# A change to a kernel

A Trainium2 kernel in Tile for eight cores. Each change is traced through the code before it is run; then its result is given, and at the end why.

## The inputs

From the reference program:

~~~python
D_MODEL = 1024
BATCH = 1
SEQ = 1024
DEPTH = 1
MEM_LEN = 256
CONV_CH = D_MODEL
CONV_K = 31
DIFF_HEADS = D_MODEL // 128
DIFF_HEAD_DIM = 64
DIFF_V_DIM = 2 * DIFF_HEAD_DIM
DIFF_WIDTH = DIFF_HEADS * DIFF_V_DIM
X_HEADS = 4
X_HEAD_DIM = D_MODEL // X_HEADS
X_WIDTH = X_HEADS * X_HEAD_DIM
N_BRANCH = 3
Q_BLOCK = 128
IN_SIZES = (
    2 * CONV_CH,
    CONV_CH,
    DIFF_WIDTH,
    DIFF_WIDTH,
    DIFF_WIDTH,
    DIFF_WIDTH,
    X_WIDTH,
    X_WIDTH,
    N_BRANCH * D_MODEL,
)
IN_COLS = sum(IN_SIZES)
IN_SPLITS = tuple(int(c) for c in np.cumsum(IN_SIZES)[:-1])
kernel_name = "hybrid_conformer_diffattn_memxattn_gated"
_drawn_inputs = setup_float32
def setup_float32(seed: int = 0) -> dict:
    key = jax.random.key(0)
    ks = jax.random.split(key, 24)
    f32 = jnp.float32
    L, D = DEPTH, D_MODEL
    def nrm(k, shape, scale):
        return jax.random.normal(k, shape, f32) * scale
    def gain(k, shape):
        return 1.0 + 0.05 * jax.random.normal(k, shape, f32)
    return {
        "x": jax.random.normal(ks[0], (BATCH, SEQ, D), f32),
        "mem": jax.random.normal(ks[1], (BATCH, MEM_LEN, D), f32),
        "norm_g": gain(ks[2], (L, D)),
        "mem_norm_g": gain(ks[3], (L, D)),
        "w_in": nrm(ks[4], (L, D, IN_COLS), D ** -0.5),
        "conv_dw": nrm(ks[5], (L, CONV_K, CONV_CH), CONV_K ** -0.5),
        "conv_dw_b": nrm(ks[6], (L, CONV_CH), 0.02),
        "conv_ln_g": gain(ks[7], (L, CONV_CH)),
        "conv_ln_b": nrm(ks[8], (L, CONV_CH), 0.02),
        "w_conv_proj": nrm(ks[9], (L, CONV_CH, D), CONV_CH ** -0.5),
        "diff_qn_g": gain(ks[10], (L, DIFF_HEAD_DIM)),
        "diff_kn_g": gain(ks[11], (L, DIFF_HEAD_DIM)),
        "lambda_q1": nrm(ks[12], (L, DIFF_HEAD_DIM), 0.1),
        "lambda_k1": nrm(ks[13], (L, DIFF_HEAD_DIM), 0.1),
        "lambda_q2": nrm(ks[14], (L, DIFF_HEAD_DIM), 0.1),
        "lambda_k2": nrm(ks[15], (L, DIFF_HEAD_DIM), 0.1),
        "diff_subln_g": gain(ks[16], (L, DIFF_V_DIM)),
        "w_diff_proj": nrm(ks[17], (L, DIFF_WIDTH, D), DIFF_WIDTH ** -0.5),
        "w_mem_kv": nrm(ks[18], (L, D, 2 * X_WIDTH), D ** -0.5),
        "x_qn_g": gain(ks[19], (L, X_HEAD_DIM)),
        "x_kn_g": gain(ks[20], (L, X_HEAD_DIM)),
        "w_x_proj": nrm(ks[21], (L, X_WIDTH, D), X_WIDTH ** -0.5),
        "w_out": nrm(ks[22], (L, D, D), D ** -0.5),
    }
def setup_float32(seed=0):
    import zlib
    import numpy as np
    out = dict(_drawn_inputs(seed))
    spreads = {}
    factors = {'mem_norm_g': 8.0,
     'conv_dw_b': 7.5,
     'conv_ln_g': 15.86,
     'conv_ln_b': 41.654,
     'diff_qn_g': 4.55,
     'diff_kn_g': 4.884,
     'lambda_q1': 3.276,
     'lambda_q2': 200.0,
     'diff_subln_g': 13.503,
     'x_qn_g': 8.0,
     'x_kn_g': 8.0}
    for name, (base, spread) in spreads.items():
        noise = np.random.default_rng([zlib.crc32(name.encode()), seed]).standard_normal(out[name].shape)
        drawn = base * np.exp(spread * noise) if base else spread * noise
        out[name] = __import__('jax').numpy.asarray(drawn.astype(out[name].dtype))
    for name, factor in factors.items():
        out[name] = (out[name] * factor).astype(out[name].dtype)
    return out
def setup_inputs():
    return {k: jnp.asarray(v).astype(jnp.bfloat16) for k, v in setup_float32(0).items()}
~~~

## The kernel

This version passes the check below.

~~~python
import numpy as np
import concourse.bass as bass
from concourse import mybir
BF = mybir.dt.bfloat16
F32 = mybir.dt.float32
H16 = mybir.dt.float16
AF = mybir.ActivationFunctionType
OP = mybir.AluOpType
AX = mybir.AxisListType
G8 = ("core_a", "core_b", "hbm")
GROUPS = [list(range(8))]
SET_N = "natural_log_exp_and_others"
SET_S = "silu_and_others"
def input_shard_spec():
    return {
        "conv_dw": (None, None, G8),
        "conv_dw_b": (None, G8),
    }
def kernel(tc, ins, outs):
    nc = tc.nc
    out = outs[0]
    ds = bass.ds
    slopes = nc.inline_tensor(
        np.repeat((2.0 ** -np.arange(1, 9)).astype(np.float32)[:, None], 128, 1), name="slopes"
    )
    with (
        tc.sbuf_pool(name="persist", bufs=1) as P,
        tc.sbuf_pool(name="work", bufs=2) as W,
        tc.psum_pool(name="psum", bufs=1) as PS,
        tc.manual_schedule(),
    ):
        def mm(dt=F32):
            return PS.tile([128, 512] if dt == F32 else [128, 1024], dt, name="mm", tag="mm", bufs=3)
        def big(dt=F32):
            return PS.tile([128, 1024] if dt == F32 else [128, 2048], dt, name="s", tag="s", bufs=2)
        pid = nc.sync.partition_id()
        hoff = (pid // 2) * 256
        c128 = pid * 128
        pe_half = nc.tensor.partition_id() % 2
        hT = P.tile([128, 2, 8, 8, 64], H16, name="hT", tag="hT")
        cin = P.tile([128, 8, 2, 128], BF, name="cin")
        xin = P.tile([128, 8, 2, 64], BF, name="xin")
        din = P.tile([128, 8, 128], BF, name="din")
        xo = P.tile([128, 1024], BF, name="xo")
        xrows = ins["x"][0].rearrange("(h t) f -> h t f", h=2)
        for h in range(2):
            nc.sync.dma_start(out=xo[64 * h:64 * h + 64], in_=xrows[h, ds(pid * 64, 64)])
        memn = P.tile([128, 2, 1024], BF, name="memn", tag="e4", bufs=2)
        nc.sync.dma_start(out=memn[:], in_=ins["mem"][0].rearrange("(b p) f -> p b f", p=128))
        win = ins["w_in"][0].rearrange("(k p) c -> p k c", p=128)
        wkv = ins["w_mem_kv"][0].rearrange("(k p) c -> p k c", p=128)
        def load_w(name, src, width=128):
            t = P.tile([128, 8, width], BF, name=name, tag=f"w{width}", bufs=7 if width == 128 else 4)
            nc.sync.dma_start(out=t[:], in_=src)
            return t
        wxk = load_w("wxk", wkv[:, :, ds(hoff, 256)], 256)
        wxv = load_w("wxv", wkv[:, :, ds(1024 + hoff, 256)], 256)
        wb = load_w("wb", win[:, :, ds(1024 + c128, 128)])
        slope = P.tile([128, 1], F32, name="slope")
        nc.sync.dma_start(out=slope[:], in_=slopes[ds(pid, 1), :].rearrange("a p -> p a"))
        ident = P.tile([128, 128], BF, name="ident")
        nc.gpsimd.memset(ident[:], 1.0)
        nc.gpsimd.affine_select(out=ident[:], in_=ident[:], compare_op=OP.is_equal, fill=0.0, base=0,
                                pattern=[[-1, 128]], channel_multiplier=1)
        idh = P.tile([128, 128], H16, name="idh")
        nc.gpsimd.tensor_copy(idh[:], ident[:])
        eps6 = P.tile([128, 1], F32, name="eps6")
        nc.gpsimd.memset(eps6[:], 1e-6)
        eps5 = P.tile([128, 1], F32, name="eps5")
        nc.gpsimd.memset(eps5[:], 1e-5)
        vec = P.tile([128, 72], F32, name="vec")
        cols = {}
        def col(key):
            return vec[:, cols[key][0]:cols[key][0] + cols[key][1]]
        def vrows(specs, base):
            n = sum(k for _, _, k, _ in specs)
            t = P.tile([n, 128], BF, name=f"vr{base}")
            r0 = 0
            for eng, key, k, srcs in specs:
                w = 128 // len(srcs)
                for j, src in enumerate(srcs):
                    eng.dma_start(out=t[r0:r0 + k, w * j:w * j + w], in_=src)
                cols[key] = (base + r0, k)
                r0 += k
            return t, n
        def vk(key):
            return [ins[key][0].rearrange("(k p) -> k p", p=128)]
        vrA, nA = vrows([(nc.scalar, "norm_g", 8, vk("norm_g")), (nc.scalar, "mem_norm_g", 8, vk("mem_norm_g")),
                         (nc.scalar, "x_kn_g", 2, vk("x_kn_g"))], 0)
        nc.scalar.preload_act_table_set(SET_N)
        vrB, nB = vrows([(nc.scalar, "conv_dw", 31, [ins["conv_dw"][0]]), (nc.scalar, "conv_dw_b", 1, vk("conv_dw_b")),
                         (nc.gpsimd, "conv_ln_g", 8, vk("conv_ln_g")), (nc.gpsimd, "conv_ln_b", 8, vk("conv_ln_b")),
                         (nc.gpsimd, "x_qn_g", 2, vk("x_qn_g")), (nc.gpsimd, "diff_subln_g", 1, vk("diff_subln_g")),
                         (nc.gpsimd, "diff_qn_g", 1, [ins["diff_qn_g"][:]] * 2),
                         (nc.gpsimd, "diff_kn_g", 1, [ins["diff_kn_g"][:]] * 2)], nA)
        o256 = P.tile([128, 128], BF, name="o256")
        nc.gpsimd.memset(o256[:], 1.0 / 256)
        ng, mg, xkg = col("norm_g"), col("mem_norm_g"), col("x_kn_g")
        def rstd(dst, src, scale, eps):
            nc.scalar.activation(dst, src, AF.Ln, bias=eps[:], scale=scale)
            nc.scalar.activation(dst, dst, AF.Exp, scale=-0.5)
        with tc.collective(
            replica_groups=GROUPS,
            shared_outs=[hT[:], cin[:], xin[:], din[:]],
            sems=6,
            stream="main",
        ) as cc:
            sems = list(cc.sems)
            def bcast(dst, src, cc=cc, sems=sems, **pat):
                s = sems.pop(0)
                inc = cc.remote_dma_broadcast_einops(dst, src, remote_sem=s, **pat)
                cc.wait_inc(s, inc, acquire=[dst])
            pv = mm(BF)
            nc.tensor.transpose(pv[:, 0:nA], vrA[:], ident[0:nA, 0:nA])
            nc.vector.tensor_copy(vec[:, 0:nA], pv[:, 0:nA])
            junk = P.tile([128, 1024], BF, name="junk", tag="vn")
            ss = P.tile([128, 1], F32, name="ss")
            xh = P.tile([128, 1024], H16, name="xh", tag="xh")
            hs = P.tile([128, 2, 8, 64], H16, name="hs", tag="hs")
            nc.vector.tensor_tensor_reduce(junk[:], xo[:], xo[:], 1.0, 0.0, OP.mult, OP.add, ss[:])
            rstd(ss[:], ss[:], 1.0 / 1024, eps6)
            nc.vector.tensor_scalar(xh[:], xo[:], ss[:], None, OP.mult)
            ph = mm(H16)
            for k in range(8):
                nc.tensor.transpose(ph[:, k * 128:(k + 1) * 128], xh[:, k * 128:(k + 1) * 128], idh[:])
            phv = ph[:].rearrange("p (k h t) -> p k h t", k=8, h=2)
            for h in range(2):
                nc.vector.tensor_tensor(hs[:, h], phv[:, :, h], ng.unsqueeze(2).broadcast_to([128, 8, 64]), OP.mult)
                bcast(hT[:, h], hs[:, h], repeat="R p k t -> S p R k t")
            hown = P.tile([128, 8, 2, 64], H16, name="hown")
            for h in range(2):
                nc.gpsimd.tensor_copy(hown[:, :, h], hs[:, h])
            hown = hown[:].rearrange("p k h t -> p k (h t)")
            wa = P.tile([128, 8, 128], BF, name="wa", tag="w128", bufs=7)
            nc.vector.memset(wa[:, 0, 0:1], 0.0)
            nc.sync.dma_start(out=wa[:], in_=win[:, :, ds(c128, 128)])
            wcg = load_w("wcg", win[:, :, ds(2048 + c128, 128)])
            wdg = load_w("wdg", win[:, :, ds(6144 + c128, 128)])
            wxg = load_w("wxg", win[:, :, ds(8192 + hoff, 256)], 256)
            wq = load_w("wq", win[:, :, ds(3072 + c128, 128)])
            wk = load_w("wk", win[:, :, ds(4096 + c128, 128)])
            wv = load_w("wv", win[:, :, ds(5120 + c128, 128)])
            wxq = load_w("wxq", win[:, :, ds(7168 + hoff, 256)], 256)
            def load_big(src, n, tag="wbig", bufs=6):
                t = P.tile([128, 8, 512], BF, name="wbig", tag=tag, bufs=bufs)
                nc.sync.dma_start(out=t[:], in_=src[:, :, n * 512:(n + 1) * 512])
                return t
            wm = [[load_big(win[:, :, 9216 + 1024 * i:10240 + 1024 * i], n) for n in range(2)] for i in range(3)]
            wov = ins["w_out"][0].rearrange("(k p) c -> p k c", p=128)
            wp = {}
            for key in ("w_x_proj", "w_conv_proj"):
                for n in range(2):
                    wp[key, n] = load_big(ins[key][0].rearrange("(k p) c -> p k c", p=128), n)
            wo = [load_w(f"wo{n}", wov[:, :, n * 256:(n + 1) * 256], 256) for n in range(4)]
            mh = P.tile([128, 2, 1024], H16, name="mh", tag="e4", bufs=2)
            mT = P.tile([128, 8, 256], H16, name="mT", tag="e4", bufs=2)
            mss = P.tile([128, 2], F32, name="mss")
            junk2 = P.tile([128, 1024], BF, name="junk2", tag="kT")
            for b in range(2):
                nc.scalar.activation(junk2[:], memn[:, b], AF.Square, accum_out=mss[:, b:b + 1])
            rstd(mss[:], mss[:], 1.0 / 1024, eps6)
            pm = big(H16)
            for b in range(2):
                nc.vector.tensor_scalar(mh[:, b], memn[:, b], mss[:, b:b + 1], None, OP.mult)
            for k in range(8):
                for b in range(2):
                    nc.tensor.transpose(pm[:, k * 256 + b * 128:k * 256 + (b + 1) * 128],
                                        mh[:, b, k * 128:(k + 1) * 128], idh[:])
            for k in range(8):
                src = pm[:, k * 256:(k + 1) * 256]
                if k % 2:
                    nc.vector.tensor_scalar(mT[:, k], src, mg[:, k:k + 1], None, OP.mult)
                else:
                    nc.scalar.activation(mT[:, k], src, AF.Copy, scale=mg[:, k:k + 1])
            def norm256(pss, n, gcol, dst):
                pn = mm()
                for d in range(2):
                    sq = W.tile([128, 512], BF, name="sq")
                    nc.scalar.activation(sq[:, :n], pss[d], AF.Square)
                    nc.tensor.matmul(pn[:, :n], lhsT=o256[:], rhs=sq[:, :n], start=d == 0, stop=d == 1)
                rr = W.tile([128, 512], F32, name="rr")
                rstd(rr[:, :n], pn[:, :n], 1.0, eps6)
                for d in range(2):
                    nc.vector.scalar_tensor_tensor(dst[:, d], pss[d], gcol[:, d:d + 1], rr[:, :n], OP.mult, OP.mult)
            xkT = P.tile([128, 2, 256], H16, name="xkT")
            xvn = P.tile([128, 2, 256], BF, name="xvn")
            xkr = W.tile([128, 512], F32, name="xkr", tag="sb")
            def mem_k():
                pk = mm()
                for d in range(2):
                    for k in range(8):
                        nc.tensor.matmul(pk[:, d * 256:(d + 1) * 256], lhsT=wxk[:, k, d * 128:(d + 1) * 128],
                                         rhs=mT[:, k], start=k == 0, stop=k == 7)
                nc.vector.tensor_copy(xkr[:], pk[:])
            def mem_v():
                pvv = mm()
                for b in range(2):
                    for k in range(8):
                        nc.tensor.matmul(pvv[:, b * 256:(b + 1) * 256], lhsT=mT[:, k, b * 128:(b + 1) * 128],
                                         rhs=wxv[:, k], start=k == 0, stop=k == 7)
                nc.vector.tensor_copy(xvn[:].rearrange("p a b -> p (a b)"), pvv[:])
            pv2 = mm(BF)
            nc.tensor.transpose(pv2[:, 0:nB], vrB[:], ident[0:nB, 0:nB])
            nc.vector.tensor_copy(vec[:, nA:nA + nB], pv2[:, 0:nB])
            cb, lng, lnb, kg = col("conv_dw_b"), col("conv_ln_g"), col("conv_ln_b"), col("diff_kn_g")
            xqg = P.tile([128, 2], F32, name="xqg")
            sg, qg = P.tile([128, 1], F32, name="sg"), P.tile([128, 1], F32, name="qg")
            dwb = P.tile([128, 31], F32, name="dwb")
            cb2 = P.tile([128, 2], F32, name="cb2")
            for rr_ in range(2):
                for cc_ in range(2):
                    nc.vector.tensor_copy(cb2[64 * cc_:64 * cc_ + 64, rr_:rr_ + 1], cb[64 * rr_:64 * rr_ + 64, :])
            nc.vector.tensor_scalar(dwb[:], col("conv_dw"), 0.5, None, OP.mult)
            nc.vector.tensor_scalar(qg[:], col("diff_qn_g"), -0.125, None, OP.mult)
            nc.vector.tensor_scalar(xqg[:], col("x_qn_g"), 1.0 / 16, None, OP.mult)
            nc.vector.tensor_scalar(sg[:], col("diff_subln_g"), 0.8, None, OP.mult)
            u = P.tile([128, 30 + 1024], BF, name="u")
            nc.gpsimd.memset(u[:, 0:30], 0.0)
            bo = P.tile([128, 128], BF, name="bo")
            nc.gpsimd.memset(bo[:], 0.0)
            nc.gpsimd.memset(bo[0:64, 0:64], 1.0 / 64)
            nc.gpsimd.memset(bo[64:128, 64:128], 1.0 / 64)
            o128 = P.tile([128, 128], BF, name="o128")
            nc.gpsimd.memset(o128[:], 1.0 / 128)
            o1k = P.tile([128, 128], BF, name="o1k")
            nc.gpsimd.memset(o1k[:], 1.0 / 1024)
            qz = P.tile([128, 2, 1024], H16, name="qz", tag="qz")
            nc.gpsimd.memset(qz[64:128, 0], 0.0)
            nc.gpsimd.memset(qz[0:64, 1], 0.0)
            lam4 = P.tile([128, 4, 64], BF, name="lam4")
            for i, nm in enumerate(("lambda_q1", "lambda_k1", "lambda_q2", "lambda_k2")):
                nc.gpsimd.dma_start(out=lam4[:, i], in_=ins[nm][0].partition_broadcast(128))
            diagw = P.tile([128, 32, 128], BF, name="diagw", tag="diagw")
            for k in range(31):
                nc.gpsimd.tensor_scalar(diagw[:, k], ident[:], dwb[:, k:k + 1], 1.0, OP.mult, OP.mult)
            biasT = P.tile([128, 1024], F32, name="biasT")
            nc.gpsimd.iota(biasT[:], pattern=[[-1, 1024]], base=896, channel_multiplier=1,
                           allow_small_or_imprecise_dtypes=True)
            nc.gpsimd.tensor_scalar(biasT[:], biasT[:], slope[:], 0.0, OP.mult, OP.add)
            nc.gpsimd.affine_select(out=biasT[:], in_=biasT[:], compare_op=OP.is_ge, fill=1e30, base=896,
                                    pattern=[[-1, 1024]], channel_multiplier=1)
            for n in range(2):
                wp["w_diff_proj", n] = load_big(ins["w_diff_proj"][0].rearrange("(k p) c -> p k c", p=128), n,
                                                *((("diagw", 1),) if n == 0 else ((),))[0])
            def proj(w, h, ps):
                for k in range(8):
                    nc.tensor.matmul(ps, lhsT=w[:, k], rhs=hT[:, h, :, k, :], start=k == 0, stop=k == 7)
                return ps
            nc.scalar.preload_act_table_set(SET_S)
            cpk = P.tile([128, 8, 2, 128], BF, name="cpk")
            cpv = cpk[:].rearrange("p s c (h t) -> p s c h t", h=2)
            dgs = P.tile([128, 1024], BF, name="dgs")
            xgs = P.tile([128, 2, 512], BF, name="xgs")
            ths = []
            for h in range(2):
                ps = proj(wb, h, mm()[:])
                th = W.tile([128, 512], BF, name="th", tag="g", bufs=2)
                nc.scalar.activation(th[:], ps, AF.Tanh, scale=0.5)
                ths.append(th)
                (mem_k, mem_v)[h]()
            for h in range(2):
                ps = proj(wa, h, mm()[:])
                nc.vector.scalar_tensor_tensor(u[:, 30 + h * 512:30 + (h + 1) * 512], ths[h][:], 1.0, ps, OP.add, OP.mult)
            for h in range(2):
                ps = proj(wcg, h, mm()[:])
                nc.scalar.activation(cpv[:, :, 1, h, :], ps.rearrange("p (s t) -> p s t", s=8), AF.Silu)
            for h in range(2):
                ps = proj(wdg, h, mm()[:])
                nc.scalar.activation(dgs[:, h * 512:(h + 1) * 512], ps, AF.Silu)
            def xproj(w, d, ps, k0=0, k1=8):
                for k in range(k0, k1):
                    nc.tensor.matmul(ps, lhsT=w[:, k, d * 128:(d + 1) * 128],
                                     rhs=hT[:, ds(pe_half, 1), :, k, :].rearrange("p a r t -> p (a r) t"),
                                     start=k == 0, stop=k == 7)
                return ps
            for d in range(2):
                ps = xproj(wxg, d, mm()[:])
                nc.scalar.activation(xgs[:, d], ps, AF.Silu)
            nc.scalar.preload_act_table_set(SET_N)
            pc = [big() for _ in range(2)]
            for k in range(31):
                for hc in range(2):
                    for ht in range(2):
                        ch, tp = slice(64 * hc, 64 * hc + 64), slice(64 * ht, 64 * ht + 64)
                        nc.tensor.matmul(pc[hc][tp, 0:512], lhsT=diagw[ch, k, ch],
                                         rhs=u[ch, ht * 512 + k:ht * 512 + k + 512],
                                         start=k == 0, stop=k == 30)
            for hc in range(2):
                for ht in range(2):
                    ch, tp = slice(64 * hc, 64 * hc + 64), slice(64 * ht, 64 * ht + 64)
                    src = pc[hc][tp, 0:512].rearrange("p (s t) -> p s t", s=8)
                    if hc == 0:
                        nc.scalar.activation(cpv[ch, :, 0, ht, :], src, AF.Identity, bias=cb2[tp, hc:hc + 1])
                    else:
                        nc.vector.tensor_scalar(cpv[ch, :, 0, ht, :], src, cb2[tp, hc:hc + 1], None, OP.add)
            bcast(cin[:], cpk[:], rearrange="R p S c t -> S p R c t")
            lj = P.tile([128, 64], F32, name="lj")
            ld = P.tile([128, 2], F32, name="ld")
            for i in range(2):
                nc.vector.tensor_tensor_reduce(lj[:], lam4[:, 2 * i], lam4[:, 2 * i + 1], 1.0, 0.0, OP.mult, OP.add,
                                               ld[:, i:i + 1])
            nc.scalar.activation(ld[:], ld[:], AF.Exp)
            nlam = P.tile([128, 1], F32, name="nlam")
            nc.vector.tensor_tensor(nlam[:], ld[:, 1:2], ld[:, 0:1], OP.subtract)
            nc.vector.tensor_scalar(nlam[:], nlam[:], -0.2, None, OP.add)
            kT = P.tile([128, 1024], H16, name="kT", tag="kT")
            vn = P.tile([128, 8, 128], BF, name="vn", tag="vn")
            sqs = {}
            def qk_a(w, h, ps):
                proj(w, h, ps)
                sq = W.tile([128, 512], BF, name="sq")
                nc.scalar.activation(sq[:], ps, AF.Square)
                return sq
            def qk_b(isq, h, ps, sq):
                sl = slice(h * 512, (h + 1) * 512)
                pn = PS.tile([128, 512], F32, name="po", tag="po", bufs=1)
                nc.tensor.matmul(pn[:], lhsT=bo[:], rhs=sq[:], start=True, stop=True)
                rr = W.tile([128, 512], F32, name="rr")
                rstd(rr[:], pn[:], 1.0, eps6)
                if isq:
                    for m in range(2):
                        p = slice(64 * m, 64 * m + 64)
                        nc.vector.scalar_tensor_tensor(qz[p, m, sl], ps[p, :], qg[p, :], rr[p, :], OP.mult, OP.mult)
                else:
                    nc.vector.scalar_tensor_tensor(kT[:, sl], ps, kg, rr[:], OP.mult, OP.mult)
            def v_a(hv):
                ps = proj(wv, hv, mm()[:])
                vt = W.tile([128, 512], BF, name="sq")
                nc.scalar.activation(vt[:], ps, AF.Copy)
                return vt
            def v_b(hv, vt):
                pt = mm(BF)
                for b in range(4):
                    nc.tensor.transpose(pt[:, b * 128:(b + 1) * 128], vt[:, b * 128:(b + 1) * 128], ident[:])
                nc.vector.tensor_copy(vn[:, 4 * hv:4 * hv + 4].rearrange("p a b -> p (a b)"), pt[:, 0:512])
            todo = [(wq, True, 0, lambda: big()[:, 0:512]), (wk, False, 0, lambda: big()[:, 0:512]),
                    (wq, True, 1, lambda: mm()[:]), (wk, False, 1, lambda: mm()[:])]
            prev = None
            for w, isq, h, alloc in todo:
                ps = alloc()
                sq = qk_a(w, h, ps)
                if prev:
                    qk_b(*prev)
                prev = (isq, h, ps, sq)
            vt0 = v_a(0)
            qk_b(*prev)
            vt1 = v_a(1)
            v_b(0, vt0)
            xqT = P.tile([128, 2, 512], H16, name="xqT", tag="xqT")
            xqp = {}
            def xq_part(d):
                xqp[d] = xproj(wxq, d, mm()[:])
                if d == 1:
                    norm256([xqp[0], xqp[1]], 512, xqg, xqT)
            xact = P.tile([128, 8, 2, 64], BF, name="xact", tag="hs")
            pT = P.tile([128, 2, 512], BF, name="pT", tag="pT")
            mst = {}
            def mem_S(b2):
                ps = mm()
                mx = W.tile([128, 2], F32, name="mx")
                l = W.tile([128, 2], F32, name="l")
                r = W.tile([128, 2], F32, name="r")
                pe = W.tile([128, 2, 256], BF, name="pe")
                pd = W.tile([128, 2, 128], BF, name="pd")
                for bb in range(2):
                    b = 2 * b2 + bb
                    for d in range(2):
                        nc.tensor.matmul(ps[:, bb * 256:(bb + 1) * 256], lhsT=xqT[:, d, b * 128:(b + 1) * 128],
                                         rhs=xkT[:, d], start=d == 0, stop=d == 1)
                nc.vector.tensor_reduce(mx[:], ps[:].rearrange("p (a b) -> p a b", a=2), AX.X, OP.max, negate=True)
                for bb in range(2):
                    nc.scalar.activation(pe[:, bb], ps[:, bb * 256:(bb + 1) * 256], AF.Exp,
                                         bias=mx[:, bb:bb + 1], accum_out=l[:, bb:bb + 1])
                nc.vector.reciprocal(r[:], l[:])
                for bb in range(2):
                    nc.vector.tensor_scalar(pd[:, bb], ident[:], r[:, bb:bb + 1], None, OP.mult)
                mst[b2] = (pe, pd)
            def mem_P(b2):
                pe, pd = mst[b2]
                pt = mm()
                for bb in range(2):
                    for kb in range(2):
                        nc.tensor.matmul(pt[:, kb * 256 + bb * 128:kb * 256 + (bb + 1) * 128],
                                         lhsT=pe[:, bb, kb * 128:(kb + 1) * 128], rhs=pd[:, bb],
                                         start=True, stop=True)
                nc.scalar.activation(pT[:, :, b2 * 256:(b2 + 1) * 256],
                                     pt[:].rearrange("p (a b) -> p a b", a=2), AF.Copy)
            def mem_V():
                for d in range(2):
                    ps = mm()
                    for kb in range(2):
                        nc.tensor.matmul(ps[:], lhsT=xvn[:, kb, d * 128:(d + 1) * 128], rhs=pT[:, kb],
                                         start=kb == 0, stop=kb == 1)
                    nc.vector.tensor_tensor(xact[:, :, d, :], ps[:].rearrange("p (s t) -> p s t", s=8),
                                            xgs[:, d].rearrange("p (s t) -> p s t", s=8), OP.mult)
                bcast(xin[:], xact[:], rearrange="R p S d t -> S p R d t")
                x_gather()
            mraw = P.tile([128, 3, 1024], BF, name="mraw")
            mps = {}
            def merge(i, n, part, on_act):
                if part == 0:
                    mps[i, n] = mm()
                ps = mps[i, n]
                for k in range(4 * part, 4 * part + 4):
                    nc.tensor.matmul(ps[:], lhsT=hown[:, k], rhs=wm[i][n][:, k], start=k == 0, stop=k == 7)
                if part == 0:
                    return
                dst = mraw[:, i, n * 512:(n + 1) * 512]
                if on_act:
                    nc.scalar.activation(dst, ps[:], AF.Copy)
                else:
                    nc.vector.tensor_copy(dst, ps[:])
            c1 = P.tile([128, 8, 128], F32, name="c1", tag="e4", bufs=2)
            cq = P.tile([128, 8, 128], BF, name="cq", tag="xh")
            lst = P.tile([128, 3, 128], F32, name="lst")
            def ln_a():
                nc.scalar.activation(cq[:], cin[:, :, 0], AF.Square)
            def ln_b():
                ps = mm()
                for r in range(8):
                    nc.tensor.matmul(ps[:, 0:128], lhsT=o1k[:], rhs=cin[:, r, 0], start=r == 0, stop=r == 7)
                for r in range(8):
                    nc.tensor.matmul(ps[:, 128:256], lhsT=o1k[:], rhs=cq[:, r], start=r == 0, stop=r == 7)
                nc.vector.tensor_copy(lst[:, 0], ps[:, 0:128])
                nc.vector.tensor_tensor(lst[:, 1], lst[:, 0], lst[:, 0], OP.mult)
                nc.vector.tensor_tensor(lst[:, 1], ps[:, 128:256], lst[:, 1], OP.subtract)
                nc.vector.tensor_scalar(lst[:, 1], lst[:, 1], 0.0, None, OP.max)
                rstd(lst[:, 1], lst[:, 1], 1.0, eps5)
                g = nc.gpsimd
                g.tensor_tensor(c1[:], cin[:, :, 0], lst[:, 0:1].broadcast_to([128, 8, 128]), OP.subtract)
                g.tensor_tensor(c1[:], c1[:], lst[:, 1:2].broadcast_to([128, 8, 128]), OP.mult)
                g.tensor_tensor(c1[:], c1[:], lng.unsqueeze(2).broadcast_to([128, 8, 128]), OP.mult)
                g.tensor_tensor(c1[:], c1[:], lnb.unsqueeze(2).broadcast_to([128, 8, 128]), OP.add)
            dact = P.tile([128, 8, 2, 64], BF, name="dact")
            ops_ = [None]
            st = {}
            def att_S(i):
                nk = 128 * (i + 1)
                pss = []
                for m in range(2):
                    ps = big()
                    for c in range(0, nk, 512):
                        n = min(512, nk - c)
                        nc.tensor.matmul(ps[:, c:c + n], lhsT=qz[:, m, i * 128:(i + 1) * 128], rhs=kT[:, c:c + n],
                                         start=True, stop=True)
                    pss.append(ps)
                st[i] = [pss]
            def att_X(i):
                nk = 128 * (i + 1)
                mn = W.tile([128, 2], F32, name="mn")
                l = W.tile([128, 2], F32, name="al")
                pm = []
                for m in range(2):
                    ps = st[i][0][m]
                    sb = W.tile([128, 1024], F32, name="sb", tag="sb")
                    nc.vector.tensor_tensor_reduce(sb[:, :nk], ps[:, :nk], biasT[:, 1024 - nk:], 1.0, 3e38,
                                                   OP.add, OP.min, mn[:, m:m + 1])
                    pb = W.tile([128, 1024], BF, name=f"pb{m}")
                    nc.scalar.activation(pb[:, :nk], sb[:, :nk], AF.Exp, scale=-1.0, bias=mn[:, m:m + 1],
                                         accum_out=l[:, m:m + 1])
                    pm.append(pb)
                st[i] = [pm, l]
            def att_B(i):
                nk = 128 * (i + 1)
                pm, l = st[i]
                r = W.tile([128, 2], F32, name="ar")
                nc.vector.reciprocal(r[:], l[:])
                nc.vector.tensor_tensor(r[:, 1:2], r[:, 1:2], nlam[:], OP.mult)
                a = W.tile([128, 1024], BF, name="t2")
                nc.vector.tensor_scalar(a[:, :nk], pm[1][:, :nk], r[:, 1:2], None, OP.mult)
                nc.vector.scalar_tensor_tensor(a[:, :nk], pm[0][:, :nk], r[:, 0:1], a[:, :nk], OP.mult, OP.add)
                st[i].append(a)
            def att_C(i):
                a = st[i][2]
                pt = mm(BF)
                for j in range(i + 1):
                    nc.tensor.transpose(pt[:, j * 128:(j + 1) * 128], a[:, j * 128:(j + 1) * 128], ident[:])
                aT = W.tile([128, 8, 128], BF, name="aT")
                nc.scalar.activation(aT[:, :i + 1], pt[:, :128 * (i + 1)].rearrange("p (j q) -> p j q", q=128), AF.Copy)
                st[i].append(aT)
            def att_D(i):
                aT = st[i][3]
                if i % 4 == 0:
                    ops_[0] = PS.tile([128, 512], F32, name="po", tag="po", bufs=1)
                po = ops_[0]
                for j in range(i + 1):
                    nc.tensor.matmul(po[:, (i % 4) * 128:(i % 4 + 1) * 128], lhsT=vn[:, j], rhs=aT[:, j],
                                     start=j == 0, stop=j == i)
            def att_N(h):
                sl = slice(h * 512, (h + 1) * 512)
                po = ops_[0]
                sq = W.tile([128, 512], BF, name="sq")
                nc.scalar.activation(sq[:], po[:], AF.Square)
                pn = mm()
                nc.tensor.matmul(pn[:], lhsT=o128[:], rhs=sq[:], start=True, stop=True)
                rr = W.tile([128, 512], F32, name="rr")
                rstd(rr[:], pn[:], 1.0, eps6)
                oT = W.tile([128, 512], BF, name="oT", tag="g", bufs=2)
                nc.vector.scalar_tensor_tensor(oT[:], po[:], sg[:], rr[:], OP.mult, OP.mult)
                nc.vector.tensor_tensor(dact[:, :, h, :], oT[:].rearrange("p (s t) -> p s t", s=8),
                                        dgs[:, sl].rearrange("p (s t) -> p s t", s=8), OP.mult)
                if h == 1:
                    bcast(din[:], dact[:].rearrange("p s h t -> p s (h t)"), rearrange="R p S t -> S p R t")
            cact = P.tile([128, 8, 128], BF, name="cact", tag="xqT")
            xiv = P.tile([128, 8, 128], BF, name="xiv", tag="pT")
            acts = {"w_conv_proj": cact, "w_x_proj": xiv, "w_diff_proj": din}
            pps = {}
            def x_gather():
                for h in range(2):
                    nc.gpsimd.tensor_copy(
                        xiv[:].rearrange("p (j d) (h t) -> p j d h t", d=2, h=2)[:, :, :, h],
                        xin[:].rearrange("p (j h) d t -> p j h d t", h=2)[:, :, h])
            ya = P.tile([128, 2, 512], F32, name="ya", tag="e4", bufs=2)
            yt = P.tile([128, 2, 512], F32, name="yt", tag="yt")
            def pproj(key, n, part):
                if part == 0:
                    pps[key, n] = mm()
                ps = pps[key, n]
                for k in range(4 * part, 4 * part + 4):
                    nc.tensor.matmul(ps[:], lhsT=acts[key][:, k], rhs=wp[key, n][:, k], start=k == 0, stop=k == 7)
                if part == 1 and key != "w_diff_proj":
                    nc.vector.tensor_copy((ya if key == "w_x_proj" else yt)[:, n], ps[:])
            ce = yt[:].rearrange("p a b -> p (a b)")
            cz = c1[:].rearrange("p a b -> p (a b)")
            def conv_act(part):
                if part == 0:
                    nc.vector.scalar_tensor_tensor(ce, cz, -1.0, cz, OP.mult, OP.max)
                elif part == 1:
                    nc.scalar.activation(ce, ce, AF.Exp, scale=-1.0)
                    nc.scalar.activation(ce, ce, AF.Ln, bias=1.0)
                elif part == 2:
                    nc.vector.scalar_tensor_tensor(ce, cz, 0.0, ce, OP.min, OP.subtract)
                    nc.gpsimd.tensor_tensor(c1[:], c1[:], cin[:, :, 1], OP.mult)
                elif part == 3:
                    nc.scalar.activation(ce, ce, AF.Exp)
                else:
                    nc.vector.tensor_tensor(cact[:].rearrange("p a b -> p (a b)"), ce, cz, OP.mult)
            L = lambda f, *a: (lambda: f(*a))
            v_b(1, vt1)
            norm256([xkr[:, 0:256], xkr[:, 256:512]], 256, xkg, xkT)
            def merge_q(i, n, on_act):
                return [L(merge, i, n, part, on_act) for part in range(2)]
            xq_part(0)
            ln_a()
            ca = [L(conv_act, j) for j in range(5)]
            fill = {
                (0, 0): [L(xq_part, 1), ln_b],
                (1, 0): merge_q(0, 0, True), (1, 1): [L(mem_S, 0)],
                (2, 0): merge_q(0, 1, True)[:1], (2, 1): [L(mem_S, 1)] + merge_q(0, 1, True)[1:],
                (3, 0): merge_q(1, 0, True)[:1] + [L(mem_P, 0)],
                (3, 1): [ca[0]] + merge_q(1, 0, True)[1:] + [L(mem_P, 1)],
                (4, 0): merge_q(1, 1, True)[:1] + [mem_V], (4, 1): [ca[1]] + merge_q(1, 1, True)[1:],
                (5, 0): merge_q(2, 0, True)[:1], (5, 1): [ca[2]] + merge_q(2, 0, True)[1:],
                (6, 0): merge_q(2, 1, True)[:1], (6, 1): [ca[3]] + merge_q(2, 1, True)[1:],
                (7, 0): [L(pproj, "w_x_proj", 0, 0)], (7, 1): [ca[4], L(pproj, "w_x_proj", 0, 1)],
                (8, 0): [L(pproj, "w_x_proj", 1, 0)], (8, 1): [L(pproj, "w_x_proj", 1, 1)],
                (9, 0): [L(pproj, "w_conv_proj", 0, 0)], (9, 1): [],
            }
            for i in range(10):
                if i < 8:
                    att_S(i)
                if i > 1:
                    att_C(i - 2)
                if i < 8:
                    att_X(i)
                for f in fill.get((i, 0), []):
                    f()
                if i > 1:
                    att_D(i - 2)
                if i == 5:
                    att_N(0)
                if 0 < i < 9:
                    att_B(i - 1)
                for f in fill.get((i, 1), []):
                    f()
            att_N(1)
            pproj("w_conv_proj", 0, 1)
            pproj("w_conv_proj", 1, 0)
            pproj("w_conv_proj", 1, 1)
            nc.scalar.preload_act_table_set(SET_S)
            for i in (2, 0, 1):
                nc.scalar.activation(mraw[:, i], mraw[:, i], AF.Tanh, scale=0.5)
            yb = P.tile([128, 1024], BF, name="yb", tag="kT")
            yd = W.tile([128, 2, 512], F32, name="yd", tag="sb")
            for n in range(2):
                sl = slice(n * 512, (n + 1) * 512)
                nc.vector.scalar_tensor_tensor(ya[:, n], mraw[:, 2, sl], 1.0, ya[:, n], OP.add, OP.mult)
                nc.vector.scalar_tensor_tensor(yt[:, n], mraw[:, 0, sl], 1.0, yt[:, n], OP.add, OP.mult)
                nc.gpsimd.tensor_tensor(ya[:, n], ya[:, n], yt[:, n], OP.add)
            for n in range(2):
                sl = slice(n * 512, (n + 1) * 512)
                pproj("w_diff_proj", n, 0)
                pproj("w_diff_proj", n, 1)
                nc.vector.scalar_tensor_tensor(yd[:, n], mraw[:, 1, sl], 1.0, pps["w_diff_proj", n][:], OP.add, OP.mult)
                nc.vector.tensor_tensor(yb[:, sl], ya[:, n], yd[:, n], OP.add)
        yT = P.tile([128, 8, 128], BF, name="yT", tag="qz")
        for n in range(2):
            pt = mm(BF)
            for j in range(4):
                k = 4 * n + j
                nc.tensor.transpose(pt[:, j * 128:(j + 1) * 128], yb[:, k * 128:(k + 1) * 128], ident[:])
            nc.scalar.activation(yT[:, 4 * n:4 * n + 4], pt[:, 0:512].rearrange("p (j q) -> p j q", q=128), AF.Copy)
        oact = P.tile([128, 4, 256], BF, name="oact", tag="vn")
        oall = P.tile([128, 4, 8, 256], BF, name="oall", tag="hT")
        outv = out[0].rearrange("(h r t) f -> h t r f", h=2, r=8)
        with tc.collective(replica_groups=GROUPS, shared_outs=[oall[:]], sems=4, stream="outs") as cc2:
            sems2 = list(cc2.sems)
            for n in range(4):
                ps = mm()
                for k in range(8):
                    nc.tensor.matmul(ps[:, 0:256], lhsT=yT[:, k], rhs=wo[n][:, k], start=k == 0, stop=k == 7)
                nc.vector.scalar_tensor_tensor(oact[:, n], ps[:, 0:256], 0.5, xo[:, n * 256:(n + 1) * 256],
                                               OP.mult, OP.add)
                bcast(oall[:, n], oact[:, n], cc2, sems2, repeat="R p f -> S p R f")
                for h in range(2):
                    nc.sync.dma_start(out=outv[h, :, :, n * 256:(n + 1) * 256], in_=oall[64 * h:64 * h + 64, n])
~~~

## The check

Each version is built for the chip and then run in the instruction-level simulator with its race detector on. The run must end, and the outputs must be finite and agree with the reference within bounds. A version can fail by a data race, a semaphore race, a deadlock, NaN or inf, wrong values, a read of memory that it has not written, or a refusal by the build. The simulator fills memory that was never written with NaN and refuses most reads of bytes that still belong to an earlier tile. Tile gives a tile its slot at its first write; tiles of one tag take their slots in the order in which the code first writes them, while other ready work may be reordered; a deadlock over slots is found when the kernel is built.

## Change 1, to the kernel above

~~~diff
--- before.py
+++ after.py
@@ -1,6 +1,7 @@
 import numpy as np
 import concourse.bass as bass
 from concourse import mybir
+from concourse.libnrt import PhysicalAddress, get_dma_mask_from_physical, logical_to_physical_core_id
 BF = mybir.dt.bfloat16
 F32 = mybir.dt.float32
 H16 = mybir.dt.float16
@@ -16,6 +17,16 @@
         "conv_dw": (None, None, G8),
         "conv_dw_b": (None, G8),
     }
+def send_to_rank0(tc, cc, sem, dst, src):
+    for arm in tc.SwitchCoreId([mybir.EngineType.Pool], n=256):
+        rank = arm.logical % 8
+        phys = [logical_to_physical_core_id(arm.logical - rank + i, arm.node_id_4 & 1, trn_type="TRN2")
+                for i in range(8)]
+        pa = PhysicalAddress.from_phys(phys[0])
+        cc.remote_dma(dst[:, rank], src, remote_sem=sem, pid=pa.pnc, routing_id=pa.rid,
+                      dma_engine_mask=get_dma_mask_from_physical(phys[rank], phys[0]))
+        if rank == 0:
+            cc.wait_inc(sem, sum(get_dma_mask_from_physical(p, phys[0]).bit_count() for p in phys), acquire=[dst])
 def kernel(tc, ins, outs):
     nc = tc.nc
     out = outs[0]
@@ -611,6 +622,6 @@
                     nc.tensor.matmul(ps[:, 0:256], lhsT=yT[:, k], rhs=wo[n][:, k], start=k == 0, stop=k == 7)
                 nc.vector.scalar_tensor_tensor(oact[:, n], ps[:, 0:256], 0.5, xo[:, n * 256:(n + 1) * 256],
                                                OP.mult, OP.add)
-                bcast(oall[:, n], oact[:, n], cc2, sems2, repeat="R p f -> S p R f")
+                send_to_rank0(tc, cc2, sems2[n], oall[:, n], oact[:, n])
                 for h in range(2):
                     nc.sync.dma_start(out=outv[h, :, :, n * 256:(n + 1) * 256], in_=oall[64 * h:64 * h + 64, n])
~~~

### Trace

1. The hunks, in order.
 - The import adds `PhysicalAddress`, `get_dma_mask_from_physical` and `logical_to_physical_core_id`, which are used only in the new helper.
 - `send_to_rank0` switches over core ids on the Pool engine. It issues one `cc.remote_dma` into `dst[:, rank]` at the physical core of rank 0, and only in the rank 0 arms calls `cc.wait_inc(..., acquire=[dst])`.
 - In the tail loop, `bcast(oall[:, n], oact[:, n], cc2, sems2, ...)` becomes `send_to_rank0(tc, cc2, sems2[n], oall[:, n], oact[:, n])`. It touches `oall` (tag `hT`), `oact` (tag `vn`) and the four semaphores of stream `outs`. The two output DMAs below the call are unchanged.

2. Shapes and indices of the new send. `oall` is `[128, 4, 8, 256]` BF, so `oall[:, n]` is `[128, 8, 256]` and `dst[:, rank]` is `[128, 256]`. `oact[:, n]` is `[128, 256]` BF. The shapes and dtypes agree, and both ends are SBUF.
 - At n = 0, rank 0 fills columns 0 to 255 of its own slice, and rank 7 fills elements 1792 to 2047 of the partition row.
 - At n = 3, rank 7 fills elements 7936 to 8191, the last of 8192.
 - The old pattern `"R p f -> S p R f"` put source rank R at the same index, so the layout that the output DMA expects is unchanged on rank 0.

3. Which core is addressed? `rank = arm.logical % 8`, and `phys` lists the cores from `arm.logical - rank` to that plus 7. For logical 5, rank is 5, the list starts at 0, and `phys[0]` is the first of the group. For logical 13, rank is 5 and the list starts at 8. The destination is always the first core of the aligned group of eight, which agrees with `GROUPS` of `range(8)`. No address goes out of the group.

4. Semaphore use. The old closure popped one semaphore per call. The new call indexes `sems2[n]` for n = 0, 1, 2, 3, out of `sems=4`. Each round has its own semaphore, so increments of round 1 cannot satisfy the wait of round 0.

5. Does the count waited for equal the count sent? The sender from rank i passes `get_dma_mask_from_physical(phys[i], phys[0])` as its engine mask. The waiter adds the bit counts of the same masks for all eight p, rank 0 included, and rank 0 also sends to itself. The Trainium skill's DMA page says that each participating engine posts a +1 after its data, which fits a count by mask bits, provided the remote DMA uses every engine in its mask. The body of `remote_dma` is left out, so this is a consistency check and not a proof. It shows no mismatch: eight senders, eight terms.

6. Waiting on ranks 1 to 7. The `wait_inc` stands under `if rank == 0:`, so the other arms hold none. Since rank 0 is the only destination, no semaphore rises on the others, and an unconditional wait would never have been met. The condition therefore removes that hang. It also means that nothing is acquired into `oall` on those seven cores.

7. Who writes `oall`, core by core? The printed lines that name it are the allocation `oall = P.tile([128, 4, 8, 256], BF, name="oall", tag="hT")`, its place in `shared_outs`, the send, and the output DMA. In the old version the broadcast delivered all eight slices to every core.
 - Now, on rank 0 at n = 0, the eight senders write slices 0 to 7, and the acquire precedes the output read.
 - On rank 3 at n = 0, the send writes rank 0's SBUF, slice 3, and leaves rank 3's own `oall[:, 0]` alone. No other core names rank 3 as its target.
 - The same holds at n = 1, 2 and 3. On seven cores, none of the 16384 bytes per partition of `oall` is ever written.

8. Who reads it? The lines left in place are `for h in range(2):` and `nc.sync.dma_start(out=outv[h, :, :, n * 256:(n + 1) * 256], in_=oall[64 * h:64 * h + 64, n])`. They stand outside the switch and carry no rank condition, so each core issues both DMAs in each of the four rounds. On rank 3, the first one reads partitions 0 to 63 of `oall[:, 0]`, which is 8 × 256 × 2 = 4096 bytes per partition, and no write to those bytes as `oall` has occurred.

9. What lies in those bytes? The tag `hT` in pool `P` has `bufs=1`. `hT` is `[128, 2, 8, 8, 64]` in a 2-byte dtype: 2 × 8 × 8 × 64 × 2 = 16384 bytes. `oall` is 4 × 8 × 256 × 2 = 16384 bytes. The two take the same slot exactly. `hT` was filled by the first collective and last read by the `proj` and `xproj` matmuls. On ranks 1 to 7 the slot therefore still holds that earlier tile's float16 data, with no write by the new tile. Reading it under `oall` is the read of another tile's data that the check refuses.

10. Could the results of ranks 1 to 7 be left out of the comparison, so that sending to rank 0 alone is enough? Even if only rank 0's output were compared, the reads on the other cores would still be executed, and the refusal concerns the read rather than the compared value. If the simulator let the read pass, the output of those cores would be float16 bits read as bfloat16, which gives wrong values. The comparison comes after the read.

11. Remaining places. `oact[:, n]` is written by VectorE in the line before the send, on distinct slices per n, so a later round does not overwrite a source in flight. The source is read by a DMA issued from Pool, and neither operand is in PSUM, so the rule that GpSimd and DMA cannot touch PSUM is not engaged. No tile was added, so space is unchanged. The builder's treatment of the collective call inside switch arms is not printed.

12. Weighing. The addressing, the per-round semaphores and the count on rank 0 hold together on the page. The fault certain on every schedule is that seven of eight cores issue an unguarded output DMA from an `oall` that nothing writes there, in a slot last holding `hT`. Wrong values would follow only if that read were let through, and a refusal by the builder over the switch cannot be derived from these lines. The forecast is a refused read of stale or unwritten bytes at the first output DMA of a core other than rank 0.

Verdict before the run: it reads memory that it has not written, or goes out of bounds (chance of passing: 19 in 100).

### Result

The version read memory that it had not written, or went out of bounds.

~~~text
concourse.bass_interp.WorkerFailure: Worker process crashed during simulation: 4 (exit code 1), 5 (exit code 1), 6 (exit code 1), 8 (exit code 1)
Worker 4 raised RuntimeError: Attempt to read data for sbuf tensor oall_1315 (id: 203) accessed memory that's potentially conflicting with
- hT_109 (line 51, id: 6)
(The other workers' errors are in this exception's `raised`, and on stderr.)
~~~

## Trying a fix

Steps 7 to 9 found this fault: the message's `oall_1315` (id 203) conflicts with `hT_109` (line 51, id 6), the earlier tile of tag `hT`. This repair keeps ranks 1 to 7 from reading `oall`. Moving the output DMAs into the rank 0 arms keeps the single destination.

~~~diff
--- before.py
+++ after.py
@@ -18,5 +18,5 @@
         "conv_dw_b": (None, G8),
     }
-def send_to_rank0(tc, cc, sem, dst, src):
+def send_to_rank0(tc, cc, sem, dst, src, rows):
     for arm in tc.SwitchCoreId([mybir.EngineType.Pool], n=256):
         rank = arm.logical % 8
@@ -28,4 +28,6 @@
         if rank == 0:
             cc.wait_inc(sem, sum(get_dma_mask_from_physical(p, phys[0]).bit_count() for p in phys), acquire=[dst])
+            for h in range(2):
+                tc.nc.gpsimd.dma_start(out=rows[h], in_=dst[64 * h:64 * h + 64])
 def kernel(tc, ins, outs):
     nc = tc.nc
@@ -623,5 +625,4 @@
                 nc.vector.scalar_tensor_tensor(oact[:, n], ps[:, 0:256], 0.5, xo[:, n * 256:(n + 1) * 256],
                                                OP.mult, OP.add)
-                send_to_rank0(tc, cc2, sems2[n], oall[:, n], oact[:, n])
-                for h in range(2):
-                    nc.sync.dma_start(out=outv[h, :, :, n * 256:(n + 1) * 256], in_=oall[64 * h:64 * h + 64, n])
+                send_to_rank0(tc, cc2, sems2[n], oall[:, n], oact[:, n],
+                              [outv[h, :, :, n * 256:(n + 1) * 256] for h in range(2)])
~~~

Only the rank 0 arms read `oall`, after a `wait_inc` whose count is that arm's own, and the DMAs stay on Pool, the engine the switch names. No semaphore or tile is added. The main risk is that ranks 1 to 7 no longer write `out`: if the check compares every core, those outputs are unwritten and it fails. Whether it does is not printed, which keeps the chance near even. Chance of passing: 45 in 100.

The patched version passed the check.

The pass confirms that rank 0's gathered blocks suffice for this check, though the patched version was not run on a chip. The patch cures the read: no core reads `oall` without an acquired send. It gives up every write to `out` on ranks 1 to 7, so a caller that needs all eight outputs is not served, and it moves rank 0's output DMAs from the sync queue to Pool. No other printed line reads `oall`.

## Why change 1 failed

A push fills the receive buffer only on the cores it addresses, so a read elsewhere has no producer. Before the change, the removed `bcast(oall[:, n], ...)` pushed all eight blocks into every core's `oall`, and its acquire stood before the output DMAs on each of them.

No wait on a peer's data holds those reads back on ranks 1 to 7. Only the rank 0 arms announce a count. A read after the join waits for the largest count over the arms, and the join itself pads the other arms up to that count. The run therefore came to a read and not to a hang.

On a chip no such refusal is known; the code shows ranks 1 to 7 would store leftover float16 bytes as bfloat16, so their outputs would be wrong (not run).

The trace in hindsight. The forecast was right and by the right cause. Steps 7 to 9 decided it. Step 5 rested on the left-out body of `remote_dma`; the patched version ran to its end with that count, which bears it out for this check. Step 6's remark that no semaphore rises on the others holds for remote increments only: it leaves out the padding at the join. Step 10's question, whether only rank 0's output matters, is settled in two parts: the read is refused before any comparison, and the pass of the patched version, in which ranks 1 to 7 no longer write `out`, fits a comparison that needs only rank 0's result. The compared set is not printed.

To carry over. When a broadcast into every core becomes a send to one core, check on each other core who still writes the receive buffer before its unguarded reads, and which earlier tile held that slot.
